# A change to a kernel

A Trainium2 kernel in Tile. Each change is traced through the code before it is run; then its result is given, and at the end why.

## The inputs

From the reference program:

~~~python
D_MODEL = 1024
BATCH = 1
SEQ = 512
DEPTH = 1
N_MEM = 256
D_MIX = D_MODEL
POOL_WIDTH = D_MIX // 2
POOL_WINDOWS = (2, 4, 8, 16)
POOL_GROUPS = len(POOL_WINDOWS)
POOL_GROUP_DIM = POOL_WIDTH // POOL_GROUPS
SGU_WIDTH = D_MIX - POOL_WIDTH
SGU_HEADS = 4
SGU_HEAD_DIM = SGU_WIDTH // SGU_HEADS
CHUNK = 128
D_IN_PROJ = POOL_WIDTH + 2 * SGU_WIDTH
XATTN_HEADS = 4
XATTN_HEAD_DIM = D_MODEL // XATTN_HEADS
D_FF = 2816
CONV_WIDTH = 3
EPS = 1e-6
ATTN_HEADS = 8
HEAD_DIM = 64
ATTN_WIDTH = ATTN_HEADS * HEAD_DIM
CONV_WIDTH_2 = D_MODEL - ATTN_WIDTH
CONV_KERNEL = 31
FFN_KERNEL = 3
BLOCK_Q = 128
IN_WIDTH = 3 * ATTN_WIDTH + 2 * CONV_WIDTH_2
_drawn_inputs = setup_inputs
def setup_inputs(seed=0):
    out = dict(first_inputs(seed))
    for name, value in second_inputs(seed + 1).items():
        if name != "x":
            out[name + "_2"] = value
    return out
def setup_inputs(seed=0):
    import zlib
    import numpy as np
    out = dict(_drawn_inputs(seed))
    spreads = {}
    factors = {'sgu_g': 3.735,
     'sgu_b': 2.856,
     'norm_xattn_g': 8.0,
     'mem_norm_g': 7.955,
     'conv_b': 4.377,
     'norm1_g_2': 5.606,
     'q_norm_g_2': 8.0,
     'k_norm_g_2': 8.0,
     'conv_dw_b_2': 8.0,
     'conv_ln_g_2': 24.484,
     'conv_ln_b_2': 47.431,
     'norm2_g_2': 5.4,
     'ffn_dw_b_2': 31.167,
     'norm_ffn_g': 3.893}
    for name, (base, spread) in spreads.items():
        noise = np.random.default_rng([zlib.crc32(name.encode()), seed]).standard_normal(out[name].shape)
        drawn = base * np.exp(spread * noise) if base else spread * noise
        out[name] = __import__('jax').numpy.asarray(drawn.astype(out[name].dtype))
    for name, factor in factors.items():
        out[name] = (out[name] * factor).astype(out[name].dtype)
    return out
~~~

## The kernel

This version passes the check below.

~~~python
from contextlib import ExitStack
import numpy as np
import concourse.bass as bass
import concourse.tile as tile
from concourse import mybir
from concourse._compat import with_exitstack
from concourse.masks import make_identity
F32 = mybir.dt.float32
F32R = mybir.dt.float32r
AF = mybir.ActivationFunctionType
ALU = mybir.AluOpType
AX = mybir.AxisListType
P = 128
T = 512
NT = T // P
D = 1024
KC = D // P
M = 256
NF = 22
PARTS = ((0, 8), (8, 8), (16, 6))
EPS = 1e-6
NTAP = 31
HD = 64
UNIT = 2048
def _plan():
    plan = []
    plan += [("w_in", "sta", (2 * u, 2 * u + 1)) for u in range(2)]
    plan += [("w_in", "mov", (1024, 4 * h)) for h in range(2)]
    plan += [("w_in", "sta", (4 + 2 * u, 5 + 2 * u)) for u in range(2)]
    plan += [("wk", "sta", (2 * u, 2 * u + 1)) for u in range(4)]
    plan += [("w_out", "sta", (2 * u, 2 * u + 1)) for u in range(4)]
    plan += [("wq", "sta", (2 * u, 2 * u + 1)) for u in range(4)]
    plan += [("wv", "mov", (512 * c, 4 * h)) for c in range(2) for h in range(2)]
    plan += [("wo", "sta", (2 * u, 2 * u + 1)) for u in range(4)]
    def ffn(up, down):
        ups = [[(up, "sta", (i, NF + i)) for i in range(f0, f0 + n)] for f0, n in PARTS]
        dns = [[(down, "dwn", (2 * u, f0, n)) for u in range(4)] for f0, n in PARTS]
        return ups[0] + ups[1] + dns[0] + ups[2] + dns[1] + dns[2]
    plan += ffn("w_up", "w_down")
    glu = [[("w_in_2", "sta", (12 + i, 16 + i))] for i in range(4)]
    qkv = [[("w_in_2", "mov", (512 * c, 4 * h)) for h in range(2)] for c in range(3)]
    plan += glu[0] + qkv[0] + glu[1] + qkv[1] + qkv[2] + glu[2] + glu[3]
    plan += [("w_out_2", "hlf", (n0, k0)) for k0 in (0, 4) for n0 in (0, 4)]
    plan += ffn("w_up_2", "w_down_2")
    return plan
PLAN = _plan()
_SMALL = {}
_n = 0
for _name, _cols in (
    ("g_mix", 8), ("g_x", 8), ("g_mem", 8), ("g_ffn", 8), ("g_fin", 8), ("g_1", 8), ("g_2", 8),
    ("pool_scale", 4), ("sgu_g", 4), ("conv_w", 3 * 44), ("conv_b", 44), ("qg", 1), ("kg", 1),
    ("dw_w", NTAP * 4), ("dw_b", 4), ("ln_g", 4), ("ln_b", 4), ("fdw_w", 3 * NF), ("fdw_b", NF),
    ("inv", 4 * 16),
):
    _SMALL[_name] = (_n, _cols)
    _n += _cols
NSMALL = _n
@with_exitstack
def block_kernel(
    ctx: ExitStack,
    tc: tile.TileContext,
    xT: bass.AP,
    memT: bass.AP,
    wts: bass.AP,
    small: bass.AP,
    sguw: bass.AP,
    sgub: bass.AP,
    poolw: bass.AP,
    outT: bass.AP,
    dbg=lambda *a: None,
):
    nc = tc.nc
    pe, act, dve, pool, sp = nc.tensor, nc.scalar, nc.vector, nc.gpsimd, nc.sync
    const = ctx.enter_context(tc.tile_pool(name="const", bufs=1))
    slots = ctx.enter_context(tc.tile_pool(name="slots", bufs=1))
    wp = ctx.enter_context(tc.tile_pool(name="wp", bufs=2))
    tp = ctx.enter_context(tc.tile_pool(name="tp", bufs=4))
    psp = ctx.enter_context(tc.tile_pool(name="psp", bufs=3, space=bass.MemoryType.PSUM))
    pss = ctx.enter_context(tc.tile_pool(name="pss", bufs=2, space=bass.MemoryType.PSUM))
    def pair():
        return psp.tile([P, 2, 512], F32, tag="pp", name="pp")
    def single():
        return pss.tile([P, 512], F32, tag="ps", name="ps")
    def t4():
        return tp.tile([P, 1056], F32, tag="t4", name="t4", bufs=3)
    def t2():
        return tp.tile([P, 512], F32, tag="t2", name="t2", bufs=2)
    def col(n):
        return tp.tile([P, n], F32, tag=f"col{n}", name=f"col{n}", bufs=8)
    def keep(name, n=4):
        return const.tile([P, n], F32, tag=name, name=name)
    def v3(tl, a, b):
        return tl[:, : a * b].rearrange("p (a b) -> p a b", a=a)
    def mm3(out, wh, wl, xh, xl, start, stop, **kw):
        pe.matmul(out, wh, xh, start=start, stop=False, **kw)
        pe.matmul(out, wh, xl, start=False, stop=False, **kw)
        pe.matmul(out, wl, xh, start=False, stop=stop, **kw)
    def identity(out, in_, scale=1.0, bias=0.0):
        act.activation(out, in_, AF.Identity, scale=scale, bias=bias)
    def copy_split(hi, lo, src):
        act.copy(hi, src)
        dve.tensor_tensor(lo, src, hi.bitcast(F32), ALU.subtract)
    def scale_split(hi, lo, src, g):
        act.activation(hi, src, AF.Identity, scale=g)
        dve.scalar_tensor_tensor(lo, src, g, hi.bitcast(F32), ALU.mult, ALU.subtract)
    def over2(ap, n=2):
        return ap.unsqueeze(1).to_broadcast([P, n, ap.shape[-1]])
    def slot(name, dt=F32R, cols=2048):
        return slots.tile([P, cols], dt, tag=name, name=name)
    def part(tl, a, b, at=0):
        return tl[:, at : at + a * b].rearrange("p (a b) -> p a b", a=a)
    class Chunks:
        def __init__(self, tiles, w=T):
            self.n = UNIT // w
            self.tiles = [part(tl, self.n, w) for tl in tiles]
        def __getitem__(self, ix):
            p, k, t = ix
            if isinstance(k, slice):
                i = k.start // self.n
                return self.tiles[i][p, k.start - i * self.n : k.stop - i * self.n, t]
            return self.tiles[k // self.n][p, k % self.n, t]
    def whole(name, dt=F32R):
        return Chunks([slot(name + "0", dt), slot(name + "1", dt)])
    def half(name, a, b, dt=F32R):
        return part(slot(name, dt), a, b)
    state = {"next": 0, "ready": []}
    def prep():
        i = state["next"]
        if i == len(PLAN):
            return
        state["next"] += 1
        _, kind, place = PLAN[i]
        n = place[2] * 256 if kind == "dwn" else UNIT
        raw = wp.tile([P, UNIT], F32, tag="raw", name="raw")
        hi = wp.tile([P, UNIT], F32R, tag="whi", name="whi")
        lo = wp.tile([P, UNIT], F32R, tag="wlo", name="wlo")
        sp.dma_start(out=raw[:, :n], in_=wts[i][:, :n])
        act.copy(hi[:, :n], raw[:, :n])
        dve.tensor_tensor(lo[:, :n], raw[:, :n], hi[:, :n].bitcast(F32), ALU.subtract)
        if kind == "hlf":
            views = tuple(w.rearrange("p (k j m) -> p k j m", k=4, j=4) for w in (hi, lo))
        elif kind == "mov":
            views = tuple(w.rearrange("p (k n) -> p k n", k=4) for w in (hi, lo))
        else:
            views = tuple(w[:, :n].rearrange("p (k j m) -> p k j m", j=2, m=P) for w in (hi, lo))
        state["ready"].append(views)
    def weights():
        while len(state["ready"]) < 2 and state["next"] < len(PLAN):
            prep()
        return state["ready"].pop(0)
    def sta_unit(xh, xl, nk=KC):
        wh, wl = weights()
        pt = pair()
        for k in range(nk):
            for j in range(2):
                mm3(pt[:, j, :], wh[:, k, j, :], wl[:, k, j, :], xh[:, k, :], xl[:, k, :],
                    k == 0, k == nk - 1)
        return pt
    def mov_stage(xh, xl, nt):
        pts = [pair() for _ in range((nt + 1) // 2)]
        for half in range(2):
            wh, wl = weights()
            for kk in range(4):
                k = 4 * half + kk
                for t in range(nt):
                    out = pts[t // 2][:, t % 2, :]
                    st = slice(t * P, (t + 1) * P)
                    mm3(out, xh[:, k, st], xl[:, k, st], wh[:, kk, :], wl[:, kk, :],
                        k == 0, k == KC - 1)
        return pts
    sm = const.tile([P, NSMALL], F32, tag="sm", name="sm")
    act.dma_start(out=sm, in_=small)
    def par(name, i=0, n=1):
        o = _SMALL[name][0] + i
        return sm[:, o : o + n]
    h = whole("A", F32)
    for c in range(4):
        act.dma_start(
            out=h[:, 2 * c : 2 * c + 2, :],
            in_=xT[2 * c * P : (2 * c + 2) * P, :].rearrange("(c p) t -> p c t", p=P),
        )
    memr = half("D0", KC, M, F32)
    act.dma_start(out=memr, in_=memT.rearrange("(c p) t -> p c t", p=P))
    gt = slot("G0", F32)
    sgw, plw, sgb = (part(gt, 4, P, 512 * i) for i in range(3))
    act.dma_start(out=sgw, in_=sguw.rearrange("s (h t) -> s h t", h=4))
    act.dma_start(out=plw, in_=poolw.rearrange("c (g d) -> c g d", g=4))
    act.dma_start(out=sgb, in_=sgub.rearrange("o (h t) -> o h t", h=4).to_broadcast([P, 4, P]))
    ident = const.tile([P, P], F32, tag="ident", name="ident")
    make_identity(nc, ident)
    ones = const.tile([P, P], F32, tag="ones", name="ones")
    dve.memset(ones, 1.0)
    mhalf = const.tile([P, 32], F32, tag="mhalf", name="mhalf")
    dve.memset(mhalf, -0.5)
    negone = const.tile([P, P], F32R, tag="negone", name="negone")
    dve.tensor_scalar(negone, ones, -1.0, None, ALU.mult)
    negtri = const.tile([P, P], F32R, tag="negtri", name="negtri")
    tri = t2()
    pool.memset(tri[:, :P], -1.0)
    pool.affine_select(out=tri[:, :P], in_=tri[:, :P], compare_op=ALU.is_ge, fill=0.0, base=0,
                       pattern=[[-1, P]], channel_multiplier=1)
    dve.tensor_copy(negtri, tri[:, :P])
    identr = const.tile([P, P], F32R, tag="identr", name="identr")
    dve.tensor_copy(identr, ident)
    never = const.tile([P, P], F32R, tag="never", name="never")
    nev = t2()
    pool.memset(nev[:, :P], -1.0e30)
    pool.affine_select(out=nev[:, :P], in_=nev[:, :P], compare_op=ALU.is_ge, fill=0.0, base=0,
                       pattern=[[-1, P]], channel_multiplier=1)
    dve.tensor_copy(never, nev[:, :P])
    class Stats:
        def __init__(self, w=T):
            self.w, self.n = w, 1024 // w
            self.tiles, self.acc = [], None
        def add(self, src, scale=None, last=False):
            sq = v3(t4(), self.n, self.w)
            if scale is None:
                act.activation(sq, src, AF.Square)
            else:
                for j in range(self.n):
                    act.activation(sq[:, j, :], src[:, j, :], AF.Square, scale=scale(j))
            sq = sq.rearrange("p a t -> p (a t)")
            if self.acc is None:
                acc = tp.tile([P, 512], F32, tag="acc", name="acc", bufs=2)
                self.acc = v3(acc, 512 // self.w, self.w)
                pool.tensor_tensor(acc, sq[:, :512], sq[:, 512:], ALU.add)
            else:
                acc = self.acc.rearrange("p a t -> p (a t)")
                pool.tensor_tensor(acc, acc, sq[:, :512], ALU.add)
                pool.tensor_tensor(acc, acc, sq[:, 512:], ALU.add)
            if last:
                self.tiles = [self.acc]
        def mean(self):
            return mean_col(self.tiles, self.w)
    def mean_col(tiles, w, n=D):
        nt = w // P
        ps = single()
        chunks = [tl[:, j, :] for tl in tiles for j in range(tl.shape[1])]
        for t in range(nt):
            for i, ch in enumerate(chunks):
                pe.matmul(ps[:, t : t + 1], ch[:, t * P : (t + 1) * P], ones[:, 0:1],
                          start=i == 0, stop=i == len(chunks) - 1)
        m = col(4)
        dve.tensor_scalar(m[:, :nt], ps[:, :nt], 1.0 / n, EPS, ALU.mult, ALU.add)
        return m
    def rsqrt(m, n, name=None):
        o = keep(name) if name else col(4)
        pool.tensor_tensor(o[:, :n], m[:, :n], mhalf[:, :n], ALU.pow)
        return o
    def spread(c, w=T):
        nt = w // P
        dg = t2()
        dg3 = v3(dg, nt, P)
        dve.tensor_tensor(dg3, over2(ident, nt), c[:, :nt].unsqueeze(2).to_broadcast([P, nt, P]),
                          ALU.mult)
        ps = single()
        pe.matmul(ps[:, :w], ones, dg[:, :w], start=True, stop=True)
        rb = tp.tile([P, 512], F32, tag="rb", name="rb", bufs=2)
        act.copy(rb[:, :w], ps[:, :w])
        return rb[:, :w]
    xh, xl = whole("B"), whole("C")
    st = Stats()
    for c in range(4):
        for j in (2 * c, 2 * c + 1):
            scale_split(xh[:, j, :], xl[:, j, :], h[:, j, :], par("g_mix", j))
        st.add(h[:, 2 * c : 2 * c + 2, :], last=c == 3)
        if c == 0:
            prep()
    dh, dl = half("E0", 4, T), half("E1", 4, T)
    for u in range(2):
        pt = sta_unit(xh, xl)
        if u == 0:
            rc = rsqrt(st.mean(), NT, "rc1")
            rb = spread(rc)
        pp = v3(t4(), 2, 528)
        pool.memset(pp[:, :, :16], 0.0)
        p = pp[:, :, 16:]
        dve.tensor_tensor(p, pt, over2(rb), ALU.mult)
        s = v3(t4(), 2, 528)
        dve.tensor_tensor(s[:, :, 1:], pp[:, :, 1:], pp[:, :, :527], ALU.add)
        sums = {}
        if u == 0:
            sums[0] = s[:, 0, 16:]
            s4 = v3(t4(), 2, 528)
            dve.tensor_tensor(s4[:, 1, 16:], s[:, 1, 16:], s[:, 1, 14:526], ALU.add)
            sums[1] = s4[:, 1, 16:]
        else:
            s4 = v3(t4(), 2, 528)
            dve.tensor_tensor(s4[:, :, 3:], s[:, :, 3:], s[:, :, 1:526], ALU.add)
            dve.tensor_tensor(s[:, :, 7:], s4[:, :, 7:], s4[:, :, 3:524], ALU.add)
            sums[0] = s[:, 0, 16:]
            dve.tensor_tensor(s4[:, 1, 16:], s[:, 1, 16:], s[:, 1, 8:520], ALU.add)
            sums[1] = s4[:, 1, 16:]
        for j in range(2):
            g = 2 * u + j
            hd = col(16)
            dve.tensor_tensor(hd, sums[j][:, 0:16], par("inv", 16 * g, 16), ALU.mult)
            dve.scalar_tensor_tensor(sums[j], sums[j], 0.5 ** (g + 1), p[:, j, :],
                                     ALU.mult, ALU.subtract)
            dve.tensor_tensor(sums[j][:, 0:16], hd, p[:, j, 0:16], ALU.subtract)
            copy_split(dh[:, g, :], dl[:, g, :], sums[j])
    vps = mov_stage(xh, xl, NT)
    vsb = half("F0", NT, 512, F32)
    usb = half("F1", 4, T, F32)
    gr = slot("G1")
    sgh, sgl, plh, pll = (part(gr, 4, P, 512 * i) for i in range(4))
    memst = Stats(M)
    mt = slot("H", F32R, 4224)
    mh, ml = part(mt, KC, M), part(mt, KC, M, 2048)
    pool.affine_select(out=sgw, in_=sgw, compare_op=ALU.is_ge, fill=0.0, base=0,
                       pattern=[[0, 4], [1, P]], channel_multiplier=-1)
    copy_split(sgh, sgl, sgw)
    copy_split(plh, pll, plw)
    for c in range(KC):
        scale_split(mh[:, c, :], ml[:, c, :], memr[:, c, :], par("g_mem", c))
    for c in range(2):
        memst.add(memr[:, 4 * c : 4 * c + 4, :], last=c == 1)
    vnh, vnl = half("D0", NT, 512), half("D1", NT, 512)
    bst = tp.tile([P, NT, 6], F32, tag="bst", name="bst", bufs=1)
    mv = tp.tile([P, NT, 2], F32, tag="mv", name="mv", bufs=1)
    for t in range(NT):
        act.activation(vsb[:, t, :], vps[t // 2][:, t % 2, :], AF.Gelu, scale=rc[:, t : t + 1])
        dve.bn_stats(bst[:, t, :], vsb[:, t, :])
        dve.bn_aggr(mv[:, t, :], bst[:, t, :])
    vr = col(4)
    dve.tensor_scalar(vr, mv[:, :, 1], EPS, None, ALU.add)
    vr = rsqrt(vr, NT)
    for t in range(NT):
        dve.tensor_scalar(vsb[:, t, :], vsb[:, t, :], mv[:, t, 0:1], vr[:, t : t + 1],
                          ALU.subtract, ALU.mult)
        copy_split(vnh[:, t, :], vnl[:, t, :], vsb[:, t, :])
    for u in range(2):
        pt = sta_unit(xh, xl)
        uu = usb[:, 2 * u : 2 * u + 2, :]
        dve.tensor_tensor(uu, pt, over2(rb), ALU.mult)
        act.activation(uu, uu, AF.Gelu)
    rcm = rsqrt(memst.mean(), 2, "rcm")
    rbm = spread(rcm, M)
    yh, yl = whole("B"), whole("C")
    for u in range(2):
        pt = pair()
        for j in range(2):
            g = 2 * u + j
            mm3(pt[:, j, :], plh[:, g, :], pll[:, g, :], dh[:, g, :], dl[:, g, :], True, True)
        for j in range(2):
            g = 2 * u + j
            scale_split(yh[:, g, :], yl[:, g, :], pt[:, j, :], par("pool_scale", g))
    kh, kl = half("E0", KC, M), half("E1", KC, M)
    for q2 in range(2):
        pt = pair()
        pv = pt.rearrange("p a (b m) -> p (a b) m", b=2)
        for u in range(2):
            wh, wl = weights()
            for j in range(2):
                for k in range(KC):
                    mm3(pv[:, 2 * u + j, :], wh[:, k, j, :], wl[:, k, j, :],
                        mh[:, k, :], ml[:, k, :], k == 0, k == KC - 1)
        kt = v3(t4(), 4, M)
        dve.tensor_tensor(kt, pv, over2(rbm, 4), ALU.mult)
        copy_split(kh[:, 4 * q2 : 4 * q2 + 4, :], kl[:, 4 * q2 : 4 * q2 + 4, :], kt)
    for u in range(2):
        pt = pair()
        for j in range(2):
            hh = 2 * u + j
            for n in range(NT):
                vs = slice(hh * P, (hh + 1) * P)
                mm3(pt[:, j, n * P : (n + 1) * P], vnh[:, n, vs], vnl[:, n, vs],
                    sgh[:, hh, :], sgl[:, hh, :], True, True)
        yt = v3(t4(), 2, 512)
        for j in range(2):
            hh = 2 * u + j
            dve.scalar_tensor_tensor(
                yt[:, j, :].rearrange("p (n t) -> p n t", n=NT),
                pt[:, j, :].rearrange("p (n t) -> p n t", n=NT),
                par("sgu_g", hh), over2(sgb[:, hh, :], NT), ALU.mult, ALU.add)
        dve.tensor_tensor(yt, yt, usb[:, 2 * u : 2 * u + 2, :], ALU.mult)
        copy_split(yh[:, 4 + 2 * u : 6 + 2 * u, :], yl[:, 4 + 2 * u : 6 + 2 * u, :], yt)
    def residual(xh, xl, nxt_h, nxt_l, g, nk=KC):
        st = Stats()
        for u in range(4):
            pt = sta_unit(xh, xl, nk)
            hu = h[:, 2 * u : 2 * u + 2, :]
            dve.tensor_tensor(hu, pt, hu, ALU.add)
            for c in (2 * u, 2 * u + 1):
                scale_split(nxt_h[:, c, :], nxt_l[:, c, :], h[:, c, :], par(g, c))
            st.add(hu, last=u == 3)
        return st
    x2h, x2l = whole("F"), whole("G")
    st = residual(yh, yl, x2h, x2l, "g_x")
    dbg("h1", h)
    qh, ql = whole("B"), whole("C")
    for u in range(4):
        pt = sta_unit(x2h, x2l)
        if u == 0:
            rc = rsqrt(st.mean(), NT)
            rs = keep("rs")
            dve.tensor_scalar(rs, rc, 1.0 / 16.0, None, ALU.mult)
            nrs = keep("nrs")
            dve.tensor_scalar(nrs, rc, -1.0 / 16.0, None, ALU.mult)
        copy_split(qh[:, 2 * u : 2 * u + 2, :], ql[:, 2 * u : 2 * u + 2, :], pt)
    vh, vl = half("D0", 2, D), half("D1", 2, D)
    pth, ptl = whole("F"), whole("G")
    prs = {}
    def scores(t):
        pt = pair()
        sv = pt.rearrange("p a (b m) -> p (a b) m", b=2)
        tt = slice(t * P, (t + 1) * P)
        for hh in range(4):
            for e in range(2):
                c = 2 * hh + e
                mm3(sv[:, hh, :], qh[:, c, tt], ql[:, c, tt], kh[:, c, :], kl[:, c, :],
                    e == 0, e == 1)
        mx = col(4)
        dve.tensor_reduce(mx, sv, AX.X, ALU.max)
        dve.tensor_scalar(mx, mx, nrs[:, t : t + 1], None, ALU.mult)
        pr = v3(t4(), 4, M)
        sums = col(4)
        for hh in range(4):
            act.activation(pr[:, hh, :], sv[:, hh, :], AF.Exp, bias=mx[:, hh : hh + 1],
                           scale=rs[:, t : t + 1], accum_out=sums[:, hh : hh + 1])
        inv = col(4)
        dve.reciprocal(inv, sums)
        dve.tensor_tensor(pr, pr, inv.unsqueeze(2).to_broadcast([P, 4, M]), ALU.mult)
        prs[t] = pr
    vps = {}
    def values(i):
        c, hf = divmod(i, 2)
        if hf == 0:
            vps[c] = [single() for _ in range(2)]
        wh, wl = weights()
        for kk in range(4):
            k = 4 * hf + kk
            for m in range(2):
                ms = slice(m * P, (m + 1) * P)
                mm3(vps[c][m], mh[:, k, ms], ml[:, k, ms], wh[:, kk, :], wl[:, kk, :],
                    k == 0, k == KC - 1)
        if hf == 1:
            cs = slice(512 * c, 512 * c + 512)
            for m in range(2):
                scale_split(vh[:, m, cs], vl[:, m, cs], vps[c][m], rcm[:, m : m + 1])
    def turn_over(t):
        pr = prs.pop(t)
        tt = slice(t * P, (t + 1) * P)
        tr = pair().rearrange("p a (b t) -> p (a b) t", b=4)
        for hh in range(4):
            for m in range(2):
                pe.transpose(tr[:, 2 * hh + m, :], pr[:, hh, m * P : (m + 1) * P], ident)
        for i in (0, 4):
            copy_split(pth[:, i : i + 4, tt], ptl[:, i : i + 4, tt], tr[:, i : i + 4, :])
    scores(0)
    scores(1)
    scores(2)
    values(0)
    turn_over(0)
    scores(3)
    values(1)
    turn_over(1)
    turn_over(2)
    values(2)
    turn_over(3)
    values(3)
    oh, ol = whole("B"), whole("C")
    for hh in range(4):
        pt = pair()
        for e in range(2):
            for m in range(2):
                vs = slice((2 * hh + e) * P, (2 * hh + e + 1) * P)
                mm3(pt[:, e, :], vh[:, m, vs], vl[:, m, vs], pth[:, 2 * hh + m, :],
                    ptl[:, 2 * hh + m, :], m == 0, m == 1)
        copy_split(oh[:, 2 * hh : 2 * hh + 2, :], ol[:, 2 * hh : 2 * hh + 2, :], pt)
    x3h, x3l = whole("F"), whole("G")
    st = residual(oh, ol, x3h, x3l, "g_ffn")
    dbg("h2", h)
    def ffn(xh, xl, st, places, evacuate, finish):
        rb = None
        acts = {}
        def up(i):
            nonlocal rb
            f0, n = PARTS[i]
            ah, al = (whole(s) for s in places[i])
            acts[i] = ah, al
            for c in range(n):
                pt = sta_unit(xh, xl)
                if rb is None:
                    rb = spread(rsqrt(st.mean(), NT))
                prod = t2()
                evacuate(f0 + c, pt, rb, prod)
                copy_split(ah[:, c, :], al[:, c, :], prod)
        def down(i):
            n = PARTS[i][1]
            ah, al = acts[i]
            for u in range(4):
                pt = sta_unit(ah, al, n)
                hu = h[:, 2 * u : 2 * u + 2, :]
                dve.tensor_tensor(hu, pt, hu, ALU.add)
                if i == 2:
                    finish(u)
        up(0)
        up(1)
        down(0)
        up(2)
        down(1)
        down(2)
    turn = [0]
    ht = slot("H", F32, 4224)
    def work(n):
        turn[0] = (turn[0] + 1) % 4
        return part(ht, 2, n, 1028 * turn[0])
    def taps(dst, hs, w, b):
        identity(dst, hs[:, 2:514], scale=w(2), bias=b)
        for k in (1, 0):
            dve.scalar_tensor_tensor(dst, hs[:, k : k + 512], w(k), dst, ALU.mult, ALU.add)
    def evac1(i, pt, rb, prod):
        hs = work(514)
        pool.memset(hs[:, :, 0:2], 0.0)
        dve.tensor_tensor(hs[:, :, 2:], pt, over2(rb), ALU.mult)
        a = work(512)
        for j in range(2):
            c = i + NF * j
            taps(a[:, j, :], hs[:, j, :], lambda k: par("conv_w", 44 * k + c), par("conv_b", c))
        act.activation(a[:, 0, :], a[:, 0, :], AF.Silu)
        dve.tensor_tensor(prod, a[:, 0, :], a[:, 1, :], ALU.mult)
    fg = keep("fg", 8)
    dve.tensor_tensor(fg, par("g_fin", 0, 8), par("g_1", 0, 8), ALU.mult)
    ph, pl = (None, None)
    st3, st4 = Stats(), Stats()
    def finish1(u):
        nonlocal ph, pl
        if ph is None:
            ph, pl = whole("B"), whole("C")
        hu = h[:, 2 * u : 2 * u + 2, :]
        st3.add(hu, last=u == 3)
        st4.add(hu, scale=lambda j: par("g_fin", 2 * u + j), last=u == 3)
        for c in (2 * u, 2 * u + 1):
            scale_split(ph[:, c, :], pl[:, c, :], h[:, c, :], fg[:, c : c + 1])
    ffn(x3h, x3l, st, (("D", "E"), ("B", "C"), ("D", "E")), evac1, finish1)
    dbg("h3", h)
    cc = part(ht, 4, 544)
    cv = part(ht, 4, T, 2176)
    pool.memset(cc[:, :, 0:30], 0.0)
    tables = "natural_log_exp_and_others"
    def glu(i):
        pt = sta_unit(ph, pl)
        if i == 0:
            norms()
        ab = v3(t4(), 2, 512)
        dve.tensor_tensor(ab, pt, over2(rb2), ALU.mult)
        sig = act.activation(ab[:, 1, :], ab[:, 1, :], AF.Sigmoid)
        if i > 0:
            with tc.issue_after(sig.ins):
                act.preload_act_table_set(tables)
        dve.tensor_tensor(cc[:, i, 30:542], ab[:, 0, :], ab[:, 1, :], ALU.mult)
    rb2 = None
    def norms():
        nonlocal rb2
        m3, m4 = st3.mean(), st4.mean()
        r3 = rsqrt(m3, NT, "r3")
        t = col(4)
        dve.tensor_scalar(t, m4, EPS, None, ALU.subtract)
        dve.tensor_tensor(t, t, r3, ALU.mult)
        dve.tensor_tensor(t, t, r3, ALU.mult)
        dve.tensor_scalar(t, t, EPS, None, ALU.add)
        dve.tensor_tensor(rr, rsqrt(t, NT), r3, ALU.mult)
        dve.tensor_tensor(rr2, rr, rr, ALU.mult)
        dve.tensor_scalar(rr2, rr2, 1.0 / HD, None, ALU.mult)
        rb2 = spread(rr)
        rb3 = spread(r3)
        for u in range(4):
            hu = h[:, 2 * u : 2 * u + 2, :]
            pool.tensor_tensor(hu, hu, over2(rb3), ALU.mult)
    rr, rr2 = keep("rr"), keep("rr2")
    qT = [half("G0", 4, T), half("G1", 4, T)]
    kT = [half("F0", 4, T), half("F1", 4, T)]
    def heads(dst, gain, sc):
        gc = col(1)
        dve.tensor_scalar(gc, par(gain), sc, None, ALU.mult)
        pts = mov_stage(ph, pl, NT)
        for t in range(NT):
            src = pts[t // 2][:, t % 2, :]
            sq = t2()
            act.activation(sq, src, AF.Square)
            ms = col(8)
            dve.tensor_reduce(ms, v3(sq, 8, HD), AX.X, ALU.add)
            dve.tensor_scalar(ms, ms, rr2[:, t : t + 1], EPS, ALU.mult, ALU.add)
            rm = col(8)
            pool.tensor_tensor(rm, ms, mhalf[:, :8], ALU.pow)
            dve.tensor_scalar(rm, rm, rr[:, t : t + 1], None, ALU.mult)
            qn = t2()
            dve.tensor_tensor(v3(qn, 8, HD), src.rearrange("p (a b) -> p a b", a=8),
                              rm.unsqueeze(2).to_broadcast([P, 8, HD]), ALU.mult)
            tr = single()
            tr3 = tr.rearrange("p (a b) -> p a b", a=4)
            for hp in range(4):
                pe.transpose(tr3[:, hp, :], qn[:, hp * P : (hp + 1) * P], ident)
            ts = slice(t * P, (t + 1) * P)
            scale_split(dst[0][:, :, ts], dst[1][:, :, ts], tr3, gc)
    zs, os = {}, {}
    def sticks(hp, a):
        w = T - a * P
        zt = pair()
        z = zt[:, :, a * P :]
        for e in range(2):
            hs = slice(e * HD, (e + 1) * HD)
            mm3(z[:, e, :], kT[0][hs, hp, a * P : (a + 1) * P], kT[1][hs, hp, a * P : (a + 1) * P],
                qT[0][hs, hp, a * P :], qT[1][hs, hp, a * P :], True, False, skip_group_check=True)
            pe.matmul(z[:, e, :P], identr, never, start=False, stop=False, skip_group_check=True)
        ex = v3(t4(), 2, w)
        act.activation(ex, z, AF.Abs)
        act.activation(ex, ex, AF.Exp, scale=-1.0)
        act.activation(ex, ex, AF.Ln, bias=1.0)
        dve.scalar_tensor_tensor(ex, z, 0.0, ex, ALU.max, ALU.add)
        copy_split(*blk(hp, a), ex)
        zs[hp, a] = zt
    def breaks(hp, a):
        w = T - a * P
        zt = zs.pop((hp, a))
        z = zt[:, :, a * P :]
        for e in range(2):
            for b in range(3, a, -1):
                for s in blk(hp, b):
                    pe.matmul(zt[:, e, b * P :], negone, s[:, e, :], start=False, stop=False,
                              skip_group_check=True)
            for i, s in enumerate(blk(hp, a)):
                pe.matmul(z[:, e, :], negtri, s[:, e, :], start=False, stop=i == 1,
                          skip_group_check=True)
        wt = v3(t4(), 2, w)
        act.activation(wt, z, AF.Exp)
        wth, wtl = (part(tl, 2, w, 1024 * (a % 2)) for tl in (spd[1], spd[2]))
        copy_split(wth, wtl, wt)
        if a == 3:
            os[hp] = [single() for _ in range(2)]
        o = os[hp]
        for e in range(2):
            vs = slice(hp * P, (hp + 1) * P)
            out = o[e][:, a * P :]
            args = ((v2h, wth), (v2h, wtl), (v2l, wth))
            for i, (vv, ww) in enumerate(args):
                pe.matmul(out, vv[:, a, vs], ww[:, e, :], start=a == 3 and i == 0,
                          stop=a == 0 and i == 2, skip_group_check=True)
        if a == 0:
            for e in range(2):
                hs = slice(e * HD, (e + 1) * HD)
                copy_split(qT[0][hs, hp, :], qT[1][hs, hp, :], o[e][hs, :])
    def conv(i):
        identity(cv[:, i, :], cc[:, i, 30:542], scale=par("dw_w", 4 * 30 + i), bias=par("dw_b", i))
        for k in range(30):
            dve.scalar_tensor_tensor(cv[:, i, :], cc[:, i, k : k + 512], par("dw_w", 4 * k + i),
                                     cv[:, i, :], ALU.mult, ALU.add)
    glu(0)
    heads(qT, "qg", HD ** -0.5)
    glu(1)
    heads(kT, "kg", 1.0)
    v2h, v2l = half("E0", 4, T), half("E1", 4, T)
    pts = mov_stage(ph, pl, NT)
    for t in range(NT):
        scale_split(v2h[:, t, :], v2l[:, t, :], pts[t // 2][:, t % 2, :], rr[:, t : t + 1])
    glu(2)
    glu(3)
    spb = [slot("B0"), slot("B1"), slot("C0")]
    spd = [slot("C1"), slot("D0"), slot("D1")]
    def blk(hp, a):
        if a == 0:
            return tuple(part(spd[0], 2, 512, 1024 * i) for i in range(2))
        if a == 2:
            return tuple(part(spb[2], 2, 256, 1024 * (hp % 2) + 512 * i) for i in range(2))
        w = T - a * P
        return tuple(part(spb[hp % 2], 2, w, (0 if a == 1 else 1536) + 2 * w * i) for i in range(2))
    seq = [(hp, a) for hp in range(4) for a in (3, 2, 1, 0)]
    AHEAD = 2
    for i, x in enumerate(seq):
        if i == 0:
            for y in seq[:AHEAD]:
                sticks(*y)
        if i + AHEAD < len(seq):
            sticks(*seq[i + AHEAD])
        breaks(*x)
    for i in range(4):
        conv(i)
    ch, cl = half("D0", 4, T), half("D1", 4, T)
    mu = single()
    for i in range(4):
        pe.matmul(mu, ones, cv[:, i, :], start=i == 0, stop=i == 3)
    sqs = []
    for i in range(2):
        for j in (2 * i, 2 * i + 1):
            dve.scalar_tensor_tensor(cv[:, j, :], mu, -1.0 / 512.0, cv[:, j, :], ALU.mult, ALU.add)
        sq = v3(t4(), 2, 512)
        act.activation(sq, cv[:, 2 * i : 2 * i + 2, :], AF.Square)
        sqs.append(sq)
    def half_out(xh, xl, evacuate):
        for n0 in (0, 4):
            wh, wl = weights()
            pts = [pair(), pair()]
            for k in range(4):
                for j in range(4):
                    mm3(pts[j // 2][:, j % 2, :], wh[:, k, j, :], wl[:, k, j, :], xh[:, k, :], xl[:, k, :],
                        k == 0, k == 3)
            for u in range(2):
                evacuate(n0 // 2 + u, pts[u])
    def attended(u, pt):
        for j in range(2):
            c = 2 * u + j
            dve.scalar_tensor_tensor(h[:, c, :], h[:, c, :], par("g_fin", c), pt[:, j, :],
                                     ALU.mult, ALU.add)
    half_out(qT[0], qT[1], attended)
    rbc = spread(rsqrt(mean_col(sqs, T, 512), NT))
    for i in range(4):
        dve.tensor_tensor(cv[:, i, :], cv[:, i, :], rbc, ALU.mult)
        act.activation(cv[:, i, :], cv[:, i, :], AF.Silu, scale=par("ln_g", i), bias=par("ln_b", i))
        copy_split(ch[:, i, :], cl[:, i, :], cv[:, i, :])
    xh, xl = whole("B"), whole("C")
    st = Stats()
    def convolved(u, pt):
        hu = h[:, 2 * u : 2 * u + 2, :]
        dve.tensor_tensor(hu, pt, hu, ALU.add)
        for c in (2 * u, 2 * u + 1):
            scale_split(xh[:, c, :], xl[:, c, :], h[:, c, :], par("g_2", c))
        st.add(hu, last=u == 3)
    half_out(ch, cl, convolved)
    dbg("x3", h)
    def evac2(i, pt, rb, prod):
        hs = work(514)[:, 0, :]
        pool.memset(hs[:, 0:2], 0.0)
        dve.tensor_tensor(hs[:, 2:514], pt[:, 0, :], rb, ALU.mult)
        a = work(512)[:, 0, :]
        taps(a, hs, lambda k: par("fdw_w", NF * k + i), par("fdw_b", i))
        act.activation(a, a, AF.Silu)
        dve.tensor_tensor(prod, pt[:, 1, :], rb, ALU.mult)
        dve.tensor_tensor(prod, prod, a, ALU.mult)
    def finish2(u):
        sp.dma_start(
            out=outT[2 * u * P : (2 * u + 2) * P, :].rearrange("(c p) t -> p c t", p=P),
            in_=h[:, 2 * u : 2 * u + 2, :],
        )
    ffn(xh, xl, st, (("E", "F"), ("G", "D"), ("E", "F")), evac2, finish2)
def _pack(a):
    a = {k: np.asarray(v) for k, v in a.items()}
    f32 = np.float32
    wts = np.zeros((len(PLAN), P, UNIT), f32)
    for i, (name, kind, place) in enumerate(PLAN):
        w = a[name][0]
        if kind == "mov":
            c0, k0 = place
            u = w[k0 * P : (k0 + 4) * P, c0 : c0 + 512].reshape(4, P, 512).transpose(1, 0, 2)
        elif kind == "hlf":
            n0, k0 = place
            u = w[k0 * P : (k0 + 4) * P, n0 * P : (n0 + 4) * P].reshape(4, P, 512).transpose(1, 0, 2)
        elif kind == "sta":
            u = np.stack([w[:, n * P : (n + 1) * P].reshape(KC, P, P) for n in place], axis=2)
            u = u.transpose(1, 0, 2, 3)
        else:
            n0, f0, n = place
            u = w[f0 * P : (f0 + n) * P, n0 * P : (n0 + 2) * P].reshape(n, P, 2, P).transpose(1, 0, 2, 3)
        u = u.reshape(P, -1)
        wts[i, :, : u.shape[1]] = u
    small = np.zeros((P, NSMALL), f32)
    def put(name, v):
        o, n = _SMALL[name]
        small[:, o : o + n] = v
    def cols(v):
        return np.asarray(v).reshape(-1, P).T
    put("g_mix", cols(a["norm_mix_g"]))
    put("g_x", cols(a["norm_xattn_g"]))
    put("g_mem", cols(a["mem_norm_g"]))
    put("g_ffn", cols(a["norm_ffn_g"]))
    put("g_fin", cols(a["final_norm_g"]))
    put("g_1", cols(a["norm1_g_2"]))
    put("g_2", cols(a["norm2_g_2"]))
    put("pool_scale", cols(a["pool_scale"]))
    put("sgu_g", cols(a["sgu_g"]))
    put("conv_w", cols(a["conv_w"]))
    put("conv_b", cols(a["conv_b"]))
    put("qg", np.tile(a["q_norm_g_2"][0], 2)[:, None])
    put("kg", np.tile(a["k_norm_g_2"][0], 2)[:, None])
    put("dw_w", cols(a["conv_dw_w_2"]))
    put("dw_b", cols(a["conv_dw_b_2"]))
    put("ln_g", cols(a["conv_ln_g_2"]))
    put("ln_b", cols(a["conv_ln_b_2"]))
    put("fdw_w", cols(a["ffn_dw_w_2"]))
    put("fdw_b", cols(a["ffn_dw_b_2"]))
    counts = np.minimum(np.arange(16)[None] + 1, 2 ** (np.arange(4)[:, None] + 1))
    put("inv", (1.0 / counts).astype(f32).reshape(1, 64))
    return {
        "xT": np.ascontiguousarray(a["x"][0].T),
        "memT": np.ascontiguousarray(a["mem"][0].T),
        "wts": wts,
        "small": small,
        "sguw": np.ascontiguousarray(a["sgu_w"][0].transpose(2, 0, 1).reshape(P, 4 * P)),
        "sgub": np.ascontiguousarray(a["sgu_b"][0].reshape(1, 4 * P)),
        "poolw": np.ascontiguousarray(a["pool_w"][0].transpose(1, 0, 2).reshape(P, 4 * P)),
    }
def kernel(**inputs):
    import concourse.bacc as _bacc
    import concourse.tile as _tile
    from concourse.bass_utils import run_bass_kernel_spmd as _run
    nc = _bacc.Bacc("TRN2", target_bir_lowering=False, num_devices=1)
    arrays, args = {}, []
    for name, a in _pack(inputs).items():
        arrays[f"in_{name}"] = a
        args.append(nc.dram_tensor(f"in_{name}", a.shape, mybir.dt.from_np(a.dtype), kind="ExternalInput").ap())
    args.append(nc.dram_tensor("out_0", (D, T), F32, kind="ExternalOutput").ap())
    with _tile.TileContext(nc) as tc:
        block_kernel(tc, *args)
    res = _run(nc, [arrays], core_ids=[0])
    return np.ascontiguousarray(res.results[0]["out_0"].T).reshape(1, T, D)
~~~

## The check

Each version is built for the chip and then run in the instruction-level simulator with its race detector on. The run must end, and the outputs must be finite and agree with the reference within bounds. A version can fail by a data race, a semaphore race, a deadlock, NaN or inf, wrong values, a read of memory that it has not written, or a refusal by the build. The simulator fills memory that was never written with NaN and refuses most reads of bytes that still belong to an earlier tile. Tile gives a tile its slot at its first write; tiles of one tag take their slots in the order in which the code first writes them, while other ready work may be reordered; a deadlock over slots is found when the kernel is built.

## Change 1, to the kernel above

~~~diff
--- before.py
+++ after.py
@@ -39,7 +39,7 @@
     plan += ffn("w_up", "w_down")
     glu = [[("w_in_2", "sta", (12 + i, 16 + i))] for i in range(4)]
     qkv = [[("w_in_2", "mov", (512 * c, 4 * h)) for h in range(2)] for c in range(3)]
-    plan += glu[0] + qkv[0] + glu[1] + qkv[1] + qkv[2] + glu[2] + glu[3]
+    plan += glu[0] + glu[1] + qkv[0] + glu[2] + qkv[1] + glu[3] + qkv[2]
     plan += [("w_out_2", "hlf", (n0, k0)) for k0 in (0, 4) for n0 in (0, 4)]
     plan += ffn("w_up_2", "w_down_2")
     return plan
@@ -99,6 +99,9 @@
         act.activation(out, in_, AF.Identity, scale=scale, bias=bias)
     def copy_split(hi, lo, src):
         act.copy(hi, src)
+        dve.tensor_tensor(lo, src, hi.bitcast(F32), ALU.subtract)
+    def dve_split(hi, lo, src):
+        dve.tensor_copy(hi, src)
         dve.tensor_tensor(lo, src, hi.bitcast(F32), ALU.subtract)
     def scale_split(hi, lo, src, g):
         act.activation(hi, src, AF.Identity, scale=g)
@@ -546,7 +549,7 @@
         ab = v3(t4(), 2, 512)
         dve.tensor_tensor(ab, pt, over2(rb2), ALU.mult)
         sig = act.activation(ab[:, 1, :], ab[:, 1, :], AF.Sigmoid)
-        if i > 0:
+        if i == 3:
             with tc.issue_after(sig.ins):
                 act.preload_act_table_set(tables)
         dve.tensor_tensor(cc[:, i, 30:542], ab[:, 0, :], ab[:, 1, :], ALU.mult)
@@ -626,7 +629,7 @@
         wt = v3(t4(), 2, w)
         act.activation(wt, z, AF.Exp)
         wth, wtl = (part(tl, 2, w, 1024 * (a % 2)) for tl in (spd[1], spd[2]))
-        copy_split(wth, wtl, wt)
+        dve_split(wth, wtl, wt)
         if a == 3:
             os[hp] = [single() for _ in range(2)]
         o = os[hp]
@@ -646,16 +649,25 @@
         for k in range(30):
             dve.scalar_tensor_tensor(cv[:, i, :], cc[:, i, k : k + 512], par("dw_w", 4 * k + i),
                                      cv[:, i, :], ALU.mult, ALU.add)
+    def conv_aside(i):
+        identity(cv[:, i, :], cc[:, i, 30:542], scale=par("dw_w", 4 * 30 + i), bias=par("dw_b", i))
+        for k in range(30):
+            pr = prods[:, (30 * i + k) % 4, :]
+            identity(pr, cc[:, i, k : k + 512], scale=par("dw_w", 4 * k + i))
+            pool.tensor_tensor(cv[:, i, :], cv[:, i, :], pr, ALU.add)
+    prods = half("D0", 4, T, F32)
     glu(0)
+    glu(1)
     heads(qT, "qg", HD ** -0.5)
-    glu(1)
+    glu(2)
     heads(kT, "kg", 1.0)
+    glu(3)
     v2h, v2l = half("E0", 4, T), half("E1", 4, T)
     pts = mov_stage(ph, pl, NT)
     for t in range(NT):
         scale_split(v2h[:, t, :], v2l[:, t, :], pts[t // 2][:, t % 2, :], rr[:, t : t + 1])
-    glu(2)
-    glu(3)
+    conv_aside(0)
+    conv_aside(1)
     spb = [slot("B0"), slot("B1"), slot("C0")]
     spd = [slot("C1"), slot("D0"), slot("D1")]
     def blk(hp, a):
@@ -674,7 +686,7 @@
         if i + AHEAD < len(seq):
             sticks(*seq[i + AHEAD])
         breaks(*x)
-    for i in range(4):
+    for i in range(2, 4):
         conv(i)
     ch, cl = half("D0", 4, T), half("D1", 4, T)
     mu = single()
~~~

### Trace

1. The hunks in order.
 - `plan += glu[0] + glu[1] + qkv[0] + glu[2] + qkv[1] + glu[3] + qkv[2]`: order of ten entries of PLAN; touches `wts` indices and tags raw, whi, wlo.
 - `dve_split`: new helper, VectorE copy then VectorE subtract.
 - `if i == 3:`: one table preload instead of three.
 - `dve_split(wth, wtl, wt)`: halves in `spd[1]` (D0) and `spd[2]` (D1), offset 1024*(a%2).
 - `conv_aside` and `prods = half("D0", 4, T, F32)`: new tile on tag D0, ring of four 512-column rows; writes `cv` in `ht`.
 - Stage order: glu 0, glu 1, q heads, glu 2, k heads, glu 3, v stage; then `conv_aside(0)`, `conv_aside(1)`.
 - `for i in range(2, 4): conv(i)`: channels 0 and 1 leave the old loop.

2. Does each stage still pop its own weights? `weights()` pops PLAN entries in order. Per stage: `glu(0)` pops (12,16); `glu(1)` pops (13,17); `heads(qT...)` calls `mov_stage`, which pops two entries, columns 0, k 0 and 4; `glu(2)` pops (14,18); `heads(kT...)` pops columns 512; `glu(3)` pops (15,19); the v stage pops columns 1024. The new list has lengths 1,1,2,1,2,1,2 with exactly those contents. The view shape follows `kind`: "sta" gives [P,8,2,128] and "mov" gives [P,4,512], so each consumer gets its own shape. `_pack` enumerates the same PLAN, so host data follows. The total remains ten, and the following "hlf" entries keep their positions.

3. Can the new order starve wp or PSUM slots? `weights()` fills `ready` to two and pops one; whi and wlo have two buffers, and the matmuls of the popped unit precede the next `prep` in code. For "pp" with three buffers: `glu(0)` takes one, `glu(1)` one, `heads` two, `glu(2)` one. The fourth pair is q's second; it needs glu 0's, freed by `dve.tensor_tensor(ab, pt, ...)`. `glu(2)` needs glu 1's, whose reader is likewise earlier in the code. The v stage's pairs need k's pairs and glu 3's, read earlier. No later pair is needed to free an earlier one.

4. Is `rb2` still valid at `glu(3)`? Tag rb has two buffers; `norms()` takes rb2 and rb3 and the next user is `rbc`, after `half_out(qT[0], ...)`. All four glu calls are before it. `rr` and `rr2` are written by `norms()` inside `glu(0)`, before `heads` reads them. `norms()` still runs once, at i == 0.

5. Do `ph` and `pl` (B, C) outlive their last reader? Readers are the glu stages and three `mov_stage` calls. The first write to `slot("B0")` and the rest of `spb` comes in `sticks`, later than all of them in code. The slot hand-over waits for the releases.

6. Who holds D0 when `prods` is first written? The earlier tile is part of `whole("D")` from `up(2)` of the first ffn, read by `down(2)`. That finishes `h`, on which `st3` and `norms()` depend. `v2h, v2l` use E0 and E1, `qT` G0 and G1, `kT` F0 and F1; none is D0. `spd[1] = slot("D0")` is created after the two `conv_aside` calls and first written in `breaks(0, 3)`. First writes on the tag therefore run prods, spd[1], ch. The deciding cycle question: does `conv_aside` need anything from `breaks`? It reads `cc`, `sm` and `prods` only, so the wait of `wth` on prods' release resolves.

7. Trip the ring. i = 0, k = 0: row 0, `identity(pr, cc[:, 0, 0:512])`, then GpSimd adds into `cv[:, 0, :]`. k = 3: row 3. k = 4: row 0 again; ScalarE must wait for the add of k = 0, a write-after-read inside one tile, which Tile tracks. k = 15: row 3. k = 29: row 1. i = 1, k = 0: (30)%4 = 2, row 2, last used at k = 26, tracked again. Last: 59%4 = 3. Every row is fully written with 512 columns before its add reads it, so no NaN enters.

8. Are the cc reads written? `pool.memset(cc[:, :, 0:30], 0.0)` covers 0..29 and glu writes 30..541. The largest read is k = 29: 29..540. The starting term reads 30..541. `cc` spans 4*544 = 2176 columns, and `cv` runs 2176..4223 in a 4224-column tile. `cc[:, 0]` and `cc[:, 1]` are complete after `glu(1)`. The old `work` views in `ht` reach 3*1028 + 1028 = 4112, overlapping cv; their readers are earlier accessors of the same tile, so the first ScalarE write of cv waits for them.

9. Is the mathematics equal? Old: `cv = cc*w + cv`, taps 0..29 after tap 30 plus bias. New: same start, same `par("dw_w", 4 * k + i)`, default bias 0.0, same order of addition. Only the rounding of the product to fp32 before the add may differ. `prods` is F32, so no reduced format enters. Channels 2 and 3 go through `conv`; union is 0..3, and `mu` sums all four after that.

10. Legality. GpSimd `tensor_tensor` has `cv`, `cv`, `pr`, all SBUF; the Trainium skill's PSUM page bars GpSimd from PSUM only, and no operand is there. A Q7 core serves its own 16 partitions, and successive adds read the same partitions they wrote, so the cross-core hazard does not arise. ScalarE takes a [P,1] scale, as `scale_split` does. The name `half` is rebound only locally within `mov_stage`, and `prods` is bound before `conv_aside` is called.

11. `dve_split`: `wt` is SBUF F32 [P,2,w]; `wth` is F32R [P,2,w]. The copy takes F32 to F32R, the form of `dve.tensor_copy(negtri, tri[:, :P])`. There -1 and 0 are exact, so that line does not show rounding. `lo` is src minus whatever hi holds; if VectorE rounds into F32R as its other F32R outputs require, hi + lo reproduces wt. Should hi instead keep full bits, lo would be 0 and only the weight's reduced-format error would be left. The Trainium skill does not say which. A small residual doubt on precision stays here. In the last trip a = 0, w = 512: part at 0 uses 1024 columns; a = 1 uses 1024..1791. Alternate halves stay inside 2048. The subtract reads hi from the same engine, and the automatic DRAIN after each VectorE op does not make that safe, but Tile's tracked dependency carries the semaphore.

12. The preload. `if i == 3` leaves one preload after sigmoid 3. Between sigmoids lie Square, Identity and Copy; the first q heads already ran directly after glu 0 without a preload. The passing version also ran sigmoid after a preload of the other set (glu 1 then glu 2). The skill's ScalarE page says the compiler puts a load before every activation that needs one. Exp, Ln and Abs in `sticks` are covered the same way. `issue_after(sig.ins)` adds an edge only from a later instruction to a sigmoid, so no cycle forms.

13. Space: no new tag; `prods` is 2048 F32 columns, the size of slot D0. PSUM is unchanged at 3*2 + 2 = 8 banks. `conv_aside` uses no t4, t2 or col tile, so those rings see no new holders.

14. Weighing. No ordering or ownership fault was found. The riskiest new access is `prods` on D0, closed by `spb = ...; spd = [slot("C1"), slot("D0"), slot("D1")]` coming after both aside calls and by the tracked row reuse. The remaining doubt is the VectorE F32R copy's rounding, bounded to a small error. The forecast is a pass.

Verdict before the run: it passes the check (chance of passing: 90 in 100).

### Result

The version passed the check.

## Why change 1 passed

A near version deadlocked:

~~~text
DeadlockException: Deadlock detected!
Tile whi_5441 (needed by I-5444, InstTensorCopy from kernel.py::138) is waiting for a slot of tag 'whi' (without tag= or offset=, a tile's tag is its name) of pool 'wp' (bufs=2); all of that tag's slots are held by whi_4899, whi_5165.
Tile B0_4960 (needed by I-4980, InstTensorCopy from kernel.py::101) is waiting for a slot of tag 'B0' (without tag= or offset=, a tile's tag is its name) of pool 'slots' (bufs=1); all of that tag's slots are held by B0_4124.
[cut]
~~~

From that version to this one (the hunks that bear on the fault; 3 others are left out):

~~~diff
--- before.py
+++ after.py
@@ -40,5 +40,5 @@
     glu = [[("w_in_2", "sta", (12 + i, 16 + i))] for i in range(4)]
     qkv = [[("w_in_2", "mov", (512 * c, 4 * h)) for h in range(2)] for c in range(3)]
-    plan += glu[0] + qkv[0] + glu[1] + qkv[1] + qkv[2] + glu[2] + glu[3]
+    plan += glu[0] + glu[1] + qkv[0] + glu[2] + qkv[1] + glu[3] + qkv[2]
     plan += [("w_out_2", "hlf", (n0, k0)) for k0 in (0, 4) for n0 in (0, 4)]
     plan += ffn("w_up_2", "w_down_2")
@@ -647,13 +650,23 @@
             dve.scalar_tensor_tensor(cv[:, i, :], cc[:, i, k : k + 512], par("dw_w", 4 * k + i),
                                      cv[:, i, :], ALU.mult, ALU.add)
+    def conv_aside(i):
+        identity(cv[:, i, :], cc[:, i, 30:542], scale=par("dw_w", 4 * 30 + i), bias=par("dw_b", i))
+        for k in range(30):
+            pr = prods[:, (30 * i + k) % 4, :]
+            identity(pr, cc[:, i, k : k + 512], scale=par("dw_w", 4 * k + i))
+            pool.tensor_tensor(cv[:, i, :], cv[:, i, :], pr, ALU.add)
+    prods = half("D0", 4, T, F32)
     glu(0)
+    glu(1)
     heads(qT, "qg", HD ** -0.5)
-    glu(1)
+    glu(2)
     heads(kT, "kg", 1.0)
+    glu(3)
     v2h, v2l = half("E0", 4, T), half("E1", 4, T)
     pts = mov_stage(ph, pl, NT)
     for t in range(NT):
         scale_split(v2h[:, t, :], v2l[:, t, :], pts[t // 2][:, t % 2, :], rr[:, t : t + 1])
-    FILL = {4: 2, 10: 3}
+    conv_aside(0)
+    conv_aside(1)
     spb = [slot("B0"), slot("B1"), slot("C0")]
     spd = [slot("C1"), slot("D0"), slot("D1")]
@@ -673,8 +686,6 @@
         if i + AHEAD < len(seq):
             sticks(*seq[i + AHEAD])
-        if i in FILL:
-            glu(FILL[i])
         breaks(*x)
-    for i in range(4):
+    for i in range(2, 4):
         conv(i)
     ch, cl = half("D0", 4, T), half("D1", 4, T)
~~~

The place most easily broken is the hand-over of tags B0, B1, C0 and C1 from `ph, pl` to `spb` and `spd[0]`, each with one slot. In this kernel `sta_unit(ph, pl)` in every glu and `mov_stage(ph, pl, NT)` come before the first write of the new tiles, which `copy_split(*blk(hp, a), ex)` makes for B0 in the very first `sticks(0, 3)`. Here `glu(3)` and the v stage's `mov_stage` both precede `spb = [slot("B0"), slot("B1"), slot("C0")]`, and PLAN lists the weights in that order.

The near version called `glu(FILL[i])` at i = 4 and i = 10, after `sticks` had already asked for B0. Its message shows B0_4960 waiting on B0_4124, likely `ph`'s first half, which the late glus still had to read. At i = 4 seven `sticks` pairs stand before glu 2's pair on the three slots of tag pp, and they are freed only by `breaks`, which need the B0 halves; so glu 2 likely cannot start, and the cycle closes. The whi line fits: whi_4899 and whi_5165 are likely glu 2's and glu 3's weights, unread, and whi_5441 the first "hlf" unit. Removing FILL and placing glu 2 and 3 between the stages lets `ph, pl` be released.

That a one-slot tag's new tile waits at its first write while an earlier tile holds the slot comes from the message and the stated slot rule; that the holder keeps it until its last access is not printed there.

The trace in hindsight. Step 5 decided it: all `ph, pl` readers precede the first write of `slot("B0")`. Step 14 ranked `prods` on D0 as riskiest; the near run's message names B0. Step 3 is false where "The v stage's pairs need k's pairs and glu 3's": two v pairs, the ninth and tenth of the stage, need only two of the three slots held by the sixth to eighth (two k, one glu 3), all with earlier readers. Step 9's "Only the rounding of the product" and step 11's account of what VectorE leaves in F32R are guesses. The pass settles that both stay within the simulator's bounds; how the chip rounds is not run. It also bears out step 7 for the simulator, and of step 12 that no cycle forms. Step 6 is false where it says that `conv_aside` "reads `cc`, `sm` and `prods` only": its GpSimd add also reads `cv`, which no `breaks` writes, so the conclusion stands.

To carry over. When stages are moved around the first write of a one-slot tag, check that every reader of the tag's earlier tile stands before that write in the code, and that the weight plan follows the same order.
